# A change to a kernel

A Trainium2 kernel in raw Bass. Each change is traced through the code before it is run; then its result is given, and at the end why.

## The inputs

From the reference program:

~~~python
D_MODEL = 1024
BATCH = 1
SEQ = 256
DEPTH = 1
CHUNK = 64
N_MEM = 256
EPS = 1e-6
NEG_INF = -1e30
N_NORMS = 6
BRANCH_DIM = D_MODEL // 2
N_BRANCH = 3
HEAD_DIM = 64
A_Q_HEADS = BRANCH_DIM // HEAD_DIM
A_KV_HEADS = 2
A_GROUP = A_Q_HEADS // A_KV_HEADS
A_Q_DIM = A_Q_HEADS * HEAD_DIM
A_KV_DIM = A_KV_HEADS * HEAD_DIM
WINDOW = 128
WINDOW_CHUNKS = WINDOW // CHUNK
ATT_BLOCK = 128
SGU_CHUNK = 128
SGU_GROUPS = 4
SGU_DIM = BRANCH_DIM
SGU_GROUP_DIM = SGU_DIM // SGU_GROUPS
POOL_WINDOWS = (2, 4, 8, 16)
POOL_GROUPS = 4
POOL_DIM = BRANCH_DIM
POOL_GROUP_DIM = POOL_DIM // POOL_GROUPS
IN_SIZES = (A_Q_DIM, A_KV_DIM, A_KV_DIM, SGU_DIM, SGU_DIM, POOL_DIM, N_BRANCH * D_MODEL)
IN_DIM = A_Q_DIM + 2 * A_KV_DIM + 2 * SGU_DIM + POOL_DIM + N_BRANCH * D_MODEL
MEM_HEADS = 4
MEM_HEAD_DIM = 128
MEM_DIM = MEM_HEADS * MEM_HEAD_DIM
D_FF = 4 * D_MODEL
DEPTH_2 = 2
N_A = DEPTH_2 // 2
N_B = DEPTH_2 - N_A
N_HEADS = D_MODEL // HEAD_DIM
N_META = 16
BLOCK = 128
CONV_WIDTH = 3
def setup_inputs(seed=0):
    out = dict(first_inputs(seed))
    for name, value in second_inputs(seed + 1).items():
        if name != "x":
            out[name + "_2"] = value
    return out
def setup_inputs(seed=0):
    import zlib
    import numpy as np
    out = dict(_drawn_inputs(seed))
    spreads = {}
    factors = {'attn_sinks': 8.0,
     'norm_mix_g_2': 5.196,
     'norm_ffn_g_2': 4.959,
     'ffn_conv_b_2': 8.0,
     'rw_w1_2': 8.0,
     'rw_w2_2': 8.0,
     'rw_a0_2': 4.356,
     'rw_a1_2': 4.645,
     'rw_a2_2': 4.725,
     'rw_lnx_g_2': 64.0,
     'rw_lnx_b_2': 64.0,
     'kv_norm_g_2': 26.658,
     'final_norm_g_2': 8.082}
    for name, (base, spread) in spreads.items():
        noise = np.random.default_rng([zlib.crc32(name.encode()), seed]).standard_normal(out[name].shape)
        drawn = base * np.exp(spread * noise) if base else spread * noise
        out[name] = __import__('jax').numpy.asarray(drawn.astype(out[name].dtype))
    for name, factor in factors.items():
        out[name] = (out[name] * factor).astype(out[name].dtype)
    return out
~~~

## The kernel

This version passes the check below. Parts that the changes do not touch are left out, as marked.

~~~python
from contextlib import ExitStack
from dataclasses import dataclass
import numpy as np
import concourse.bass as bass
from concourse import mybir
ALU = mybir.AluOpType
ACT = mybir.ActivationFunctionType
F32 = mybir.dt.float32
AX_X = mybir.AxisListType.X
P = 128
D = 1024
KT = D // P
S = 256
META = 16
L = S + META
RING = 8
BLK = 8 * P
EPS = 1e-6
GN_EPS = 64e-5
NEG = -1e30
GB = 4
# ... lines 22 to 32 left out
FIRST = {}
_n = 0
for _name, _count in STREAM:
    FIRST[_name] = _n
# ... lines 37 to 46 left out
N_COLS = _n
CH = 64
LEVELS = (2, 4, 8, 16, 32)
NC = 5
def shape_constants():
# ... lines 52 to 54 left out
    parts = {
# ... lines 56 to 62 left out
        "causal0": np.concatenate([(h < t) & (t < META), (h <= t) & (t < META)], axis=1),
        "pairs": (h // 2 == t // 2) & (h > t),
        "pairs0": (h // 2 == t // 2) & (h > t) & (h < META),
        "ident64": h == t,
        "scan": np.tile(((np.arange(L) != 0) & (np.arange(L) % CH != META)).astype(np.float32), (P, 1)),
    }
    c2 = np.arange(2 * P)[None, :]
# ... lines 70 to 75 stand in the diff
    back[:16] = heads.transpose(2, 1, 0)
    parts["from_head"] = back.reshape(P, KT * P)
    parts["strict_neg"] = np.where(r < c, 0.0, NEG)
    parts["meta_rows"] = np.repeat(h < META, 8, axis=1)
    t = np.arange(16) + 1
    parts["inv_cnt"] = np.tile(np.concatenate([1.0 / np.minimum(t, w) for w in (2, 4, 8, 16)]), (P, 1))
    at, n = {}, 0
    for k, v in parts.items():
# ... lines 84 to 86 left out
CONSTS, CONST_AT = shape_constants()
class Chain:
    def __init__(self, eng, sem):
        self.eng, self.sem, self.n, self.loop = eng, sem, 0, None
    def __call__(self, ins):
        ins.then_inc(self.sem, 1)
        self.n += 1
        self.eng.wait_ge(self.sem, self.n if self.loop is None else self.loop * self.per + self.n)
# ... lines 95 to 99 left out
class Marks:
    def __init__(self, sem, names):
        self.sem, self.names, self.next = sem, names.split(), 0
    def reach(self, ins, name):
        assert self.names[self.next % len(self.names)] == name, (self.names[self.next], name)
        self.next += 1
        ins.then_inc(self.sem, 1)
    def wait(self, eng, name, it=None):
        n = self.names.index(name) + 1
        eng.wait_ge(self.sem, n if it is None else it * len(self.names) + n)
class Steps:
    def __init__(self, sem, steps):
        self.sem, self.at, n = sem, {}, 0
        for step in steps.split():
            name, count = step.split(":")
            self.at[name], n = n, n + int(count)
    def wait(self, eng, name, n=1):
        eng.wait_ge(self.sem, self.at[name] + n)
# ... lines 118 to 139 left out
        self.t, self.width, self.at = tensor, width, 0
# ... lines 141 to 152 left out
def program(nc, stream, x_t, mem_t, meta_t, cols_d, consts_d, sinks_d, ws_t, b_sp, w_pool,
            w1_d, a1_d, g1_d, w2_d, a2_d, g2_d, out_t):
    with ExitStack() as ctx:
        def sem(name):
            return ctx.enter_context(nc.semaphore(name))
        ring = ctx.enter_context(nc.sbuf_tensor("ring", [P, RING, BLK], F32))
# ... lines 159 to 161 left out
        small = ctx.enter_context(nc.sbuf_tensor("small", [P, 64], F32))
        rs = ctx.enter_context(nc.sbuf_tensor("rs", [P, L], F32))
        width = (212863 // 4) - (RING * BLK + CONSTS.shape[1] + N_COLS + KT * L + 64 + L) - 16
        width -= width % 8
        arena = ctx.enter_context(nc.sbuf_tensor("arena", [P, width], F32))
        ps = ctx.enter_context(nc.psum_tensor("ps", [P, 8, 512], F32))
        def const(name, rows=P):
            a, b = CONST_AT[name]
            return consts[0:rows, a:b]
        def col(name, k, rows=P):
            return cols[0:rows, COLS[name] + k:COLS[name] + k + 1]
        def col_wide(name, k, n, t):
            a = COLS[name] + k
            return cols[:, a:a + n].unsqueeze(2).to_broadcast([P, n, t])
        def over(a, n):
            return a.unsqueeze(1).to_broadcast([P, n, a.shape[1]])
        ident = const("ident")
# ... lines 179 to 196 left out
        lora_at = one.at
# ... lines 198 to 229 left out
        used = sem("blocks_used")
# ... lines 231 to 234 left out
        ev = {}
# ... lines 236 to 277 left out
        def product_at(y, i, p, more=1):
            bank, at = y.place[p]
# ... lines 280 to 285 left out
        def arrived(eng, b, it=None):
            v = 16 * (b // RING + 1)
            eng.wait_ge(landed[b % RING], v if it is None else it * 16 + v)
# ... lines 289 to 291 left out
        kkn, r_y = ar[:, 0], ar[:, 1]
        bb, k2 = bk[:, 0], bk[:, 1]
        vv, gg = two.take(KT, L), two.take(KT, L)
        lw_at = two.at
        lw = two.take(KT, L)
        s16a, s16b = two.take(L), two.take(L)
# ... lines 298 to 301 left out
        tw, ta, tg0, tg1 = two.take(L), two.take(L), two.take(L), two.take(L)
# ... lines 303 to 308 left out
        xm = [two.take(KT, L) for _ in range(3)]
# ... lines 310 to 314 left out
        en = two.take(KT, L)
# ... lines 316 to 377 left out
        four = Space(arena, width)
        ZW = L + (L - P) + META
# ... lines 380 to 382 left out
        assert four.at <= KT * L * 2 + 4 * L + F2 * L
        ZC = [0, L, L + L - P]
        for name in ("upq", "rw_r", "rw_k", "rw_v", "lora", "exp_kk", "exp_rk", "rw_o", "ffa_up", "ffa_down",
# ... lines 386 to 396 stand in the diff
            return t0, META if c == 0 else CH
        def levels_of(c):
            return LEVELS[:3] if c == 0 else LEVELS
# ... lines 400 to 402 left out
        u_ready, t_added = [sem(f"inv_u{i}") for i in range(2)], [sem(f"inv_added{i}") for i in range(2)]
        def past(c, more):
            return sum(len(levels_of(d)) + more for d in range(c % 2, c, 2))
# ... lines 406 to 410 left out
        o_ready, o_copied = sem("chunk_out"), sem("chunk_out_copied")
# ... lines 412 to 420 left out
        def take_wait(eng):
            eng.sem_inc(passed, 1)
        def gps(n, w=L):
            return ps[:, n, 0:w]
        def second_sync(sp):
            for i in range(4):
                sp.wait_ge(final, i + 1)
# ... lines 428 to 433 stand in the diff
                if k_mix > 1:
                    pe.wait_ge(mixed, k_mix)
                for k in range(KT):
                    if k_mix == 1 and k % 2 == 0:
                        pe.wait_ge(mix_part, k // 2 + 1)
                    last = mm(ps[0:m1 - m0, bank, 0:L], w[:, k, m0:m1], buf[:, k, :], k == 0, k == KT - 1)
                if mark:
                    pe2.reach(last, mark)
            lora_in(xm[0], w1s, 0, 64, 4, "w1", 1)
            lora_in(xm[1], a1s, 0, 64, 5, "a1", 2)
            pe.wait_ge(rooted, 9)
            lora_in(xm[2], g1s, 0, P, 6, None, 3)
            lora_in(xm[2], g1s, P, 160, 7, "g1", 3)
            pe.sem_inc(ev["rw_r"], GB)
            pe.sem_inc(ev["rw_k"], GB)
# ... lines 449 to 454 stand in the diff
                    j = j0 + n
                    pe.wait_ge(ev["lora"], j + 1)
                    o = gps(4 + j % GB)
                    last = mm(o, w[0:src.shape[0], n * P:(n + 1) * P], src, True, w_b is None)
                    if w_b is not None:
                        last = mm(o, w_b[0:32, n * P:(n + 1) * P], src_b, False, True)
                    last.then_inc(lora_mm, 1)
            act2m.wait(pe, "tg1")
            lora_out(w2s, tw[0:64, :], 0)
            pe.wait_ge(ev["rw_r"], GB + 8)
# ... lines 465 to 480 stand in the diff
            dve2.wait(pe, "kk_sq")
            to_heads(xx, 0, "kk_sum")
            lora_out(g2s, tg0[:, :], 16, g2t, tg1[0:32, :])
            pe.wait_ge(mixed, 6)
            dve2.wait(pe, "kk_inv")
# ... lines 486 to 513 stand in the diff
                mm(gps(bank), const("mean"), sqb[:, 0, :], True, False)
                pe.wait_ge(res_sq, 8 * i + 8)
                mm(gps(bank), const("mean"), sqb[:, 7, :], False, True).then_inc(summed, 1)
            def ffn(name, i, before):
                up, down = name + "_up", name + "_down"
                pe.sem_inc(ev[up], GB)
                pe.wait_ge(ev[before], GB + 6)
                tiles(up, FIRST[up], 2 * F2, hf, L, norm=lambda k: pe.wait_ge(res_scaled, 8 * i + k + 1),
# ... lines 522 to 527 left out
            pe.sem_inc(ev["sb_k"], GB)
            pe.wait_ge(ev["ffa_down"], 6)
            tiles("sb_k", FIRST["sb_k"], 2, hf, L, bank0=4, norm=lambda k: pe.wait_ge(res_scaled, 8 + k + 1),
# ... lines 531 to 534 left out
            pe.sem_inc(ev["sb_v"], GB)
            seven_products(pe, mm, "sb_v", lambda: pe.wait_ge(ev["sb_k"], GB + 8))
            pe.wait_ge(ev["sb_v"], GB + 6)
            pe.sem_inc(ev["sb_q"], GB)
# ... lines 539 to 547 left out
        def seven_products(pe, mm, name, second=None):
# ... lines 549 to 553 left out
            for i in range(y.i0, y.n):
# ... lines 555 to 558 left out
                for g, n in enumerate(y.groups):
                    b, done = y.block(i, g), 4 * y.group(i, g)
# ... lines 561 to 568 left out
                    for p in ORDER:
                        if p in (6, 7, 3):
                            pe.wait_ge(w_summed, done + {6: 2, 7: 3, 3: 4}[p])
                        bank = y.place[p][0]
# ... lines 573 to 585 left out
        def weight_sums(dve, tt, name, i, g):
            y = SEVEN[name]
            b, done = y.block(i, g), 4 * y.group(i, g)
# ... lines 589 to 600 left out
        def x_sums(link, tt, name, at=slice(None)):
# ... lines 602 to 607 left out
        def seven_vector(dve, tt, name, quads, then=None):
# ... lines 609 to 618 left out
        def chunk_tensor(pe, mm):
# ... lines 620 to 635 left out
            def slope(c):
                bank = 2 * (c % 2)
# ... lines 638 to 723 left out
            def answer(c):
# ... lines 725 to 730 left out
                for q in range(KT):
                    for p in range(2):
                        last = mm(ps[HALF[p], 5, q * CH:q * CH + w], uv[c % 2][:, q, p, :],
                                  gram[c][:, q, p, CH:CH + w], True, c == 0)
                    if c:
                        for p in range(2):
                            r = HALF[p]
# ... lines 738 to 743 stand in the diff
            grams(1)
            flip(0)
            flip(1)
# ... lines 747 to 810 left out
            solve(3)
            grow_y(4, 32)
            gain(3)
# ... lines 814 to 823 stand in the diff
            with eng.Fori(0, 2) as it:
                turn(2, it)
                turn(3, it)
            for t in range(6, 10):
                turn(t, None)
        def unit(eng, s, u, it):
            if u >= 0:
                eng.wait_ge(s, u + 1 if it is None else it * 2 + (u + 1))
# ... lines 832 to 873 left out
        def load_lora(act):
            for dst, src in ((w1s, w1_d), (a1s, a1_d), (g1s, g1_d), (w2s[0:64, :], w2_d), (a2s[0:64, :], a2_d),
                             (g2s, g2_d[0:P, :]), (g2t[0:32, :], g2_d[P:160, :])):
                act.dma_start(dst, src).then_inc(ld_l, 16)
        def second_scalar(act, link, f, root, squares_of_res):
            cp = nc.scalar.copy
            squares_of_res(xm[0], res, res_up, 0)
            root(6, L, which=9)
            pe2.wait(act, "w1")
            act2m.reach(f(tw[0:64, :], ps[0:64, 4, 0:L], ACT.Tanh), "tw")
            pe2.wait(act, "a1")
            act2m.reach(cp(ta[0:64, :], ps[0:64, 5, 0:L]), "ta")
# ... lines 886 to 891 stand in the diff
                    f(ep, cum, ACT.Exp).then_inc(decays_up, 1)
                    f(en, cum, ACT.Exp, scale=-1.0).then_inc(decays_up, 1)
                    f(epre, epre, ACT.Exp).then_inc(decays_up, 1)
                if j == 16:
                    dve2.wait(act, "kk_floor")
                    act2m.reach(f(s16a[0:16, :], s16a[0:16, :], ACT.Sqrt), "kk_root")
                act.wait_ge(lora_mm, j + 1)
                n, src = j % 8, gps(4 + j % GB)
                if j < 8:
                    ins = f(lw[:, n, :], src, ACT.Sigmoid, bias=col("w0", n))
                elif j < 16:
                    ins = f(bb[:, n, :], src, ACT.Sigmoid, bias=col("a0", n))
                else:
                    ins = cp(gg[:, n, :], src)
                ins.then_inc(ev["lora"], 1)
            for j in range(8):
# ... lines 908 to 919 stand in the diff
            root(7, L, which=11)
            for name in ("sb_k", "sb_v", "sb_q"):
                for i in range(SEVEN[name].i0, 4):
# ... lines 923 to 925 left out
            ffn_scalar(act, f, root, "ffb", 1, 12)
            residual_scalar(act, f, "ffb_down", ("fin_g", 0), seven=0)
            root(4, L, which=13)
        def residual_scalar(act, f, name, gain, seven):
            for j in range(KT):
# ... lines 931 to 933 left out
                f(sqb[:, j, :], res[:, j, :], ACT.Square).then_inc(res_sq, 1)
                f(hf[:, j, :], res[:, j, :], ACT.Copy, scale=col(gain[0], gain[1] + j)).then_inc(res_scaled, 1)
# ... lines 936 to 958 left out
        def chunk_scalar(act):
            f, cp = nc.scalar.activation, nc.scalar.copy
            def turn(c):
                if c < NC - 1:
# ... lines 963 to 965 left out
                    for p in range(2):
                        src = ps[:, 6 + p, :].rearrange("p (q j) -> p q j", q=KT)
                        if c:
                            ins = cp(low[c % 2][:, :, p, :], src)
                        else:
                            ins = f(low[0][:, :, p, :], src, ACT.Copy, scale=const("meta_rows")[:, 0:1])
                        ins.then_inc(low_copied, 1)
                act.wait_ge(turned, 2 * c + 2 if c < NC - 1 else 2 * c + 1)
                if c >= 2:
                    act.wait_ge(o_ready, c - 1)
                for p in range(2):
                    s_ = HALF[1 - p]
                    cp(uv[c % 2][s_, :, p, :], ps[s_, 5, :].rearrange("p (q j) -> p q j", q=KT)).then_inc(v_copied, 1)
            def keys(c):
# ... lines 980 to 984 left out
                cp(akv[c % 2], ps[:, 6, :].rearrange("p (q j) -> p q j", q=KT)).then_inc(akv_copied, 1)
            def upper(c):
                act.wait_ge(uu_ready, c + 1)
                cp(uv[c % 2][HALF[1], :, 1, :], ps[HALF[1], 4, :].rearrange("p (q j) -> p q j", q=KT)
                   ).then_inc(u_upper, 1)
            def answer(c):
                t0, w = span_of(c)
# ... lines 992 to 1002 stand in the diff
                unit(act, k_vt, u, it)
                unit(act, k_o, u - 2, it)
                nc.scalar.copy(vk2[:, b], ps[:, 7, 0:3 * P].rearrange("p (a b) -> p a b", a=3)).then_inc(k_vk, 1)
                unit(act, k_z, u, it)
                f(ee[b], ps[:, 2 * b:2 * b + 2, 0:ZW], ACT.Abs, scale=0.125).then_inc(k_abs, 1)
                unit(act, k_abs, u, it)
                f(ee[b], ee[b], ACT.Exp, scale=-1.0).then_inc(k_exp, 1)
                unit(act, k_exp, u, it)
                f(ee[b], ee[b], ACT.Ln, bias=one_c).then_inc(k_ln, 1)
            if 1 <= t <= 8:
                u, b = t - 1, (t - 1) % 2
                unit(act, k_arg, u, it)
# ... lines 1015 to 1020 stand in the diff
            link(tt(hn, res[:], col_wide("mix_g", 0, KT, L), ALU.mult))
            normed_to(hn, 9, L, 4)
            dve.wait_ge(normed, 2)
            for i in range(4):
                c = slice(2 * i, 2 * i + 2)
                link(tt(xx[:, c, :], hnp[:, c, 0:L], hn[:, c, :], ALU.subtract))
                for k in (2 * i, 2 * i + 1):
                    last = stt(out=xm[0][:, k, :], in0=xx[:, k, :], scalar=col("rw_mix", 8 + k), in1=hn[:, k, :],
                               op0=ALU.mult, op1=ALU.add)
                last.then_inc(mix_part, 1)
            dve.sem_inc(mixed, 1)
            for j, (which, buf) in enumerate(((4, 1), (5, 2), (0, 0), (2, 1), (3, 2)), 1):
                if j >= 3:
                    pe2.wait(dve, ("w1", "a1", "g1")[j - 3])
# ... lines 1035 to 1037 left out
                last.then_inc(mixed, 1)
            dve.wait_ge(mixed, 6)
            take("rw_r", FIRST["rw_r"], 8, r_y, L)
            dve.wait_ge(ev["lora"], GB + 8)
            link(ts(lw, lw, -float(np.exp(-0.5)), None, ALU.mult))
            for q in range(KT):
                ins = v.tensor_tensor_scan(cum[:, q, :], const("scan"), lw[:, q, :], 0.0, ALU.mult, ALU.add)
            link(ins)
            tt(epre, cum, lw, ALU.subtract).then_inc(decays_summed, 1)
# ... lines 1047 to 1050 left out
            pe2.wait(dve, "kk_sum")
            dve2.reach(ts(s16a[0:16, :], ps[0:16, 0, 0:L], 1e-24, None, ALU.max), "kk_floor")
            act2m.wait(dve, "kk_root")
            dve2.reach(v.reciprocal(s16a[0:16, :], s16a[0:16, :]), "kk_inv")
            dve.wait_ge(ev["lora"], GB + 16)
            link(stt(out=hnp[:, :, 0:L], in0=bb, scalar=-1.0, in1=col_wide("k_a", 0, KT, L), op0=ALU.add,
                     op1=ALU.mult))
# ... lines 1058 to 1073 stand in the diff
            stt(out=kkn, in0=kkn, scalar=-1.0, in1=epre, op0=ALU.mult, op1=ALU.mult)
# ... lines 1075 to 1102 stand in the diff
                    tt(res[:, j, :], res[:, j, :], gps(j % GB), ALU.add).then_inc(ev[name], 1)
            def quads_to_res(name, i, which, queries=False):
                y = SEVEN[name]
                q = QUADS[name][i % 2]
# ... lines 1107 to 1127 left out
                dve.wait_ge(used, y.block(i + 1))
# ... lines 1129 to 1139 left out
            def quads_scaled(name, i, dst):
# ... lines 1141 to 1145 left out
                dve.wait_ge(used, y.block(i + 1))
                dve.wait_ge(p1_kept, y.pair(i) + 1)
                link(tt(u2, p1, product_at(y, i, 6), ALU.add))
                tt(quarters[:, 2, :], p1, product_at(y, i, 2), ALU.add)
                link(tt(uv, two(7), over(u2, 2), ALU.add))
                tt(quarters[:, 0:4:3, :], uv, two(4), ALU.add)
# ... lines 1152 to 1158 stand in the diff
            seven_vector(dve, tt, "rw_o", lambda i: quads_to_res("rw_o", i, 0))
            inverse_root(10, L)
            ffn_vector(dve, link, tt, stt, "ffa", 0)
# ... lines 1162 to 1166 left out
            for j in range(2):
                dve.wait_ge(used, FIRST["sb_k"] + j + 1)
                tt(kT[:, j, :], gps(4 + j), rs[:, 0:L], ALU.mult).then_inc(ev["sb_k"], 1)
# ... lines 1170 to 1187 left out
            for i in range(4):
                part = hf[:, 2 * i:2 * i + 2, META:L]
                tt(part, part, over(rs[:, META:L], 2), ALU.mult).then_inc(final, 1)
        def ffn_vector(dve, link, tt, stt, name, layer):
# ... lines 1192 to 1194 left out
            def pair(m, it=None):
                add = (lambda x: x) if it is None else (lambda x: it * 8 + x)
                addp = (lambda x: x) if it is None else (lambda x: it * 4 + x)
                for s in (2 * m, 2 * m + 1):
                    dve.wait_ge(used, add(b + s + 1))
                    tt(uu[:, s % 4, :], gps(s % GB), rs[:, 0:L], ALU.mult).then_inc(ev[name + "_up"], 1)
                for s in (2 * m, 2 * m + 1):
                    dve.wait_ge(ffc, add(layer * 2 * F2 + s + 1))
                    for back, tap in ((1, 1), (2, 0)):
# ... lines 1204 to 1206 left out
                        ins = stt(out=c, in0=uu[:, s % 4, 0:L - back], scalar=w, in1=c, op0=ALU.mult,
# ... lines 1208 to 1210 left out
                        else:
                            ins.then_inc(conv_done, 1)
                dve.wait_ge(conv_done, add(layer * 2 * F2 + 2 * m + 2))
                dve.wait_ge(ffs, addp(layer * F2 + m + 1))
                dst = act2[:, m, :] if it is None else act2[:, bass.ds(it * 4 + m, 1), :]
                tt(dst, cu[:, (2 * m) % 4, :], cu[:, (2 * m + 1) % 4, :], ALU.mult).then_inc(ffm, 1)
# ... lines 1217 to 1222 left out
                link.leave(5)
            weight_sums(dve, tt, name + "_down", 0, 0)
            for m in (20, 21):
# ... lines 1226 to 1232 stand in the diff
            def grams(c):
                for hq in range(2):
                    dve.wait_ge(gram_ready, 2 * c + hq + 1)
                    for p in range(2):
                        tt(gram[c][:, 4 * hq:4 * hq + 4, p, :],
                           ps[:, 4 + 2 * hq + p, :].rearrange("p (q j) -> p q j", q=4),
                           over(const("causal" if c else "causal0"), 4), ALU.mult).then_inc(gram_masked, 1)
            def slope(c):
                dve.wait_ge(slope_ready, c + 1)
                if c >= 2:
                    dve.wait_ge(u_ready[c % 2], past(c, 1))
                tt(ysb[c % 2], blocks(2 * (c % 2)), over(const("pairs" if c else "pairs0"), KT),
                   ALU.mult).then_inc(y_masked[c % 2], 1)
                dve.wait_ge(y_masked[c % 2], past(c, 1) + 1)
                tt(tm[c % 2], ysb[c % 2], ident, ALU.add).then_inc(t_added[c % 2], 1)
            def flip(c):
                dve.wait_ge(u_ready[c % 2], past(c, 1) + 1)
                tt(tmt[c], blocks(2 * (c % 2)), ident, ALU.add).then_inc(t_added[c % 2], 1)
            def grow_y(c, m):
                li = LEVELS.index(m)
                dve.wait_ge(y_ready[c % 2], past(c, 0) + li + 1)
                dve.wait_ge(u_ready[c % 2], past(c, 1) + li + 1)
                tt(ysb[c % 2], blocks(2 * (c % 2)), over(const(f"level{m}"), KT), ALU.mult).then_inc(y_masked[c % 2], 1)
            def grow_u(c, m):
                li = LEVELS.index(m)
                dve.wait_ge(u_ready[c % 2], past(c, 1) + li + 2)
# ... lines 1259 to 1334 left out
            recall(3)
            grow_u(4, 16)
            lower(3)
# ... lines 1338 to 1345 stand in the diff
            if t <= 7:
                b = t % 2
                unit(dve, k_abs, t, it)
                unit(dve, k_w, t - 2, it)
                z = ps[:, 2 * b:2 * b + 2, 0:ZW]
                for a, w in diag:
                    stt(out=zs[b][:, :, a:a + w], in0=z[:, :, a:a + w], scalar=0.125,
# ... lines 1353 to 1355 left out
                ts(ll[b], z, 0.125, 0.0, ALU.mult, ALU.max).then_inc(k_zr, 1)
# ... lines 1357 to 1360 left out
            if t <= 7:
                unit(dve, k_ln, t, it)
                unit(dve, k_zr, t, it)
                stt(out=ll[b], in0=ll[b], scalar=-1.0, in1=ee[b], op0=ALU.mult,
                    op1=ALU.subtract).then_inc(k_l1, 1)
# ... lines 1366 to 1370 left out
            if t >= 2:
                u = t - 2
                unit(dve, k_o, u, it)
                dst = oT[:, u, :] if it is None else oT[:, bass.ds(it * 2 + u, 1), :]
# ... lines 1375 to 1433 left out
        def _(pe):
            def mm(out, lhs, rhs, start=True, stop=True):
                return nc.tensor.matmul(out, lhs, rhs, start=start, stop=stop)
            def tiles(name, b0, n, rhs, t, j0=0, norm=None, bank0=0, after=None):
                e = ev[name]
                def body(s, it=None):
                    b, j = b0 + s, j0 + s
                    arrived(pe, b, it)
                    pe.wait_ge(e, j + 1 if it is None else it * RING + (j + 1))
                    for k in range(KT):
                        if callable(norm) and s == 0:
                            norm(k)
                        elif norm and s == 0:
                            slice_done(norm_part, normed, norm, k)
                        last = mm(ps[:, bank0 + j % GB, 0:t], ring[:, b % RING, k * P:(k + 1) * P], rhs[:, k, :],
                                  k == 0, k == KT - 1)
                    last.then_inc(used, 1)
                turns = n // RING if n >= 2 * RING else 0
                head = n - turns * RING
                for s in range(head):
                    body(s)
                    if s == 0 and after:
                        after()
                if turns:
                    with pe.Fori(0, turns) as it:
                        for s in range(head, head + RING):
                            body(s, it)
# ... lines 1461 to 1493 left out
            pe.sem_inc(ev["gate"], GB)
            tiles("gate", FIRST["in"] + 18, 8, h, S)
# ... lines 1496 to 1506 left out
            tiles("gate", FIRST["in"] + 26, 16, h, S, j0=8)
# ... lines 1508 to 1553 left out
            for u in range(24):
# ... lines 1555 to 1558 left out
                src = (ya, yb, yc)[u % 3]
# ... lines 1560 to 1684 left out
        def _(act):
            link = Chain(act, act_chain)
            f = nc.scalar.activation
            def root(bank, t, scale=1.0, which=0):
                act.wait_ge(summed, which)
                f(rs[:, 0:t], ps[:, bank, 0:t], ACT.Sqrt, bias=eps_c, scale=scale).then_inc(rooted, 1)
# ... lines 1691 to 1703 left out
            for j in range(4, 18):
# ... lines 1705 to 1708 left out
                src = ps[:, j % GB, 0:S]
# ... lines 1710 to 1744 left out
            for g in range(4):
                last = f(yc[:, g, :], ps[:, 2 + g // 2, (g % 2) * S:(g % 2 + 1) * S], ACT.Copy,
                         scale=col("pool_scale", g))
# ... lines 1748 to 1752 left out
            def squares_of_y(name, n, t, g, sc, sqv=None, ybuf=None, n0=0, seven=False):
                for j in range(n):
# ... lines 1755 to 1757 left out
                    ins = f(sq2(sqv)[:, j, :], sq2(ybuf, 1)[:, j, :], ACT.Square)
# ... lines 1759 to 1773 left out
            def square(dst, src):
                f(dst, src, ACT.Square).then_inc(tail_act.sem, 1)
# ... lines 1776 to 1794 left out
            for e in range(8):
                act.wait_ge(mm_m, e // 4 + 1)
                ins = f(msc[:, e, :], ps[:, 4 + e // 2, (e % 2) * 256:(e % 2) * 256 + 256], ACT.Exp,
                        bias=small[:, 16 + e:17 + e], scale=128 ** -0.5, accum_out=small[:, 24 + e:25 + e])
# ... lines 1799 to 1815 left out
            def scaled_hf(hh):
                for k in range(KT):
                    tail_dve.wait(act, ("res_ym0", "res_ym1")[hh], k // 4 + 1)
                    f(h[:, k, HALVES[hh]], xr[:, k, HALVES[hh]], ACT.Copy,
                      scale=col("g_norm", 32 + k)).then_inc(tail_act.sem, 1)
# ... lines 1821 to 1845 left out
        def _(dve):
            link = Chain(dve, dve_chain)
            v = nc.vector
            tt, stt, ts = v.tensor_tensor, v.scalar_tensor_tensor, v.tensor_scalar
# ... lines 1850 to 1860 left out
            def normed_to(dst, which, t, n):
                inverse_root(which, t)
                for i in range(4):
                    part = dst[:, 2 * i:2 * i + 2, :]
# ... lines 1865 to 1892 left out
            for r in range(2):
# ... lines 1894 to 1898 left out
                for q in range(8 // per):
                    ins = stt(out=sc[:, per * q:per * q + per, :],
# ... lines 1901 to 1937 left out
            for u in range(24):
# ... lines 1939 to 1943 left out
                src, g = ps[:, u % GB, 0:S], gates[:, 8 * br + n, :]
# ... lines 1945 to 2143 left out
    both = lambda w: w.reshape(*w.shape[:-1], 2, F2, P).swapaxes(-3, -2).reshape(w.shape)
    up2 = both(a["ffn_up_2"])
    parts = {
        "in": blocks_of(w_in), "branch": pair(br), "out": blocks_of(a["w_out"][0]),
        "mem_kv": blocks_of(a["w_kv_mem"][0]), "mem_q": blocks_of(a["w_q_mem"][0]), "mem_o": pair(mem_o),
        "up": blocks_of(a["w_up"][0]), "down": deep_blocks(a["w_down"][0], 4),
        "rw_r": blocks_of(a["rw_wr_2"][0]), "rw_k": blocks_of(a["rw_wk_2"][0]),
        "rw_v": blocks_of(a["rw_wv_2"][0]), "rw_o": blocks_of(a["rw_wo_2"][0]),
# ... lines 2152 to 2162 left out
    g1 = a["rw_g1_2"][0]
    wide = lambda w: np.ascontiguousarray(w.reshape(KT, P, -1).transpose(1, 0, 2))
    ins = {
        "stream": stream, "x_t": feature_tiles(a["x"][0]), "mem_t": feature_tiles(a["mem"][0]),
        "meta_t": feature_tiles(a["meta_tokens_2"]), "cols": np.ascontiguousarray(cols),
        "consts": CONSTS, "sinks": np.tile(a["attn_sinks"], (P, 1)),
        "ws_t": np.ascontiguousarray(a["w_spatial"][0].transpose(2, 0, 1)),
        "b_sp": a["b_spatial"][0].reshape(1, 512),
# ... lines 2171 to 2182 left out
~~~

## The check

Each version is built for the chip and then run in the instruction-level simulator with its race detector on. The run must end, and the outputs must be finite and agree with the reference within bounds. A version can fail by a data race, a semaphore race, a deadlock, NaN or inf, wrong values, a read of memory that it has not written, or a refusal by the build. The simulator fills memory that was never written with NaN and refuses most reads of bytes that still belong to an earlier tile. The race detector takes semaphore waits and drains, with what follows from them, as order. Queue order serves between TensorE's matmuls and transposes, except in the row-tile case below; on another engine it does not order a compute instruction's write after an earlier compute instruction's read, whatever the distance. It also counts as data races, when nothing orders them, two engines on one PSUM bank and 32-partition quadrant, reads included; two matmuls from different row tiles of one tiling mode into one bank and quadrant; and two Pool instructions in which different Q7 cores both read or both write the same 16 partitions, the cores being counted from each operand's start partition. A wait on an engine's compute instruction covers its earlier compute instructions. Most reads of SBUF or PSUM bytes last written under another tensor's name are refused, padding included.

## Change 1, to the kernel above

~~~diff
--- before.py
+++ after.py
@@ -70,6 +70,7 @@
     parts["att1"] = np.where(((r < 64) & (c2 >= 192)) | ((r >= 64) & (c2 < 64)), NEG, 0.0)
     for m in LEVELS:
         parts[f"level{m}"] = (h // (2 * m) == t // (2 * m)) & (h % (2 * m) >= m) & (t % (2 * m) < m)
+    parts["centre"] = (r == c) - (r // CH == c // CH) / CH
     heads = (2 * np.arange(KT)[None, :, None] + r[:, :, None] // 64) == np.arange(16)[None, None, :]
     parts["to_head"] = heads.reshape(P, KT * 16)
     back = np.zeros((P, KT, P))
@@ -386,11 +387,23 @@
                      "sb_k", "sb_v", "sb_q", "sb_o", "ffb_up", "ffb_down"):
             ev[name] = sem("ev_" + name)
         ld_l = sem("ld_lora")
-        mixed, mix_part, gated, centred_sq = sem("mixed"), sem("mixed_slices"), sem("gated"), sem("centred_squares")
-        lora_mm, head_mm, lnx, y_root = sem("lora_mm"), sem("head_mm"), sem("lnx"), sem("y_root")
-        pe2 = Marks(sem("time_mix_pe"), "w1 a1 g1 kk_sum rk_sum y_sum yv_sum")
-        act2m = Marks(sem("time_mix_act"), "tw ta tg tg1 kk_root")
-        dve2 = Marks(sem("time_mix_dve"), "kk_sq kk_floor kk_inv rk kkn rk_kept mu var y_inv")
+        mixed, mix_part, gated = sem("mixed"), sem("mixed_slices"), sem("gated")
+        lora_mm, head_mm = sem("lora_mm"), sem("head_mm")
+        pe2 = Marks(sem("time_mix_pe"), "heads_turned w1 a1 g1 kk_sum rk_sum")
+        act2m = Marks(sem("time_mix_act"), "tw ta tg tg1 heads_kept kk_root")
+        dve2 = Marks(sem("time_mix_dve"), "heads_scaled kk_sq kk_floor kk_inv rk kkn rk_kept")
+        y_pe = Steps(sem("y_pe"), "centred_a:4 sum_a:1 spread_a:4 centred_b:1 sum_b:1 spread_b:1")
+        y_act = Steps(sem("y_act"), "squared_a:4 root_a:1 squared_b:1 root_b:1")
+        y_dve = Steps(sem("y_dve"), "gated_a:4 var_a:1 inv_a:1 gated_b:1 var_b:1 inv_b:1")
+        TA, TB = META + CH * (NC - 2), CH
+        PART_A, PART_B = slice(0, TA), slice(TA, L)
+        BANK_A, SPREAD_A = (2, 3, 0, 1), (2, 3, 7, 6)
+        rkv, y_sq = en, k2
+        head_at = lora_at + KT * (64 + 64 + 160) + 4 * D + 5 * KT * L + KT * NC
+        assert head_at + 6 * P <= width
+        def scaled_heads(n):
+            return (arena[:, head_at + n * P:head_at + (n + 1) * P] if n < 6 else rs[:, (n - 6) * P:(n - 5) * P])[0:16, :]
+        heads_by_gain = xm[2][:, 0, 0:KT * 16].rearrange("p (n h) -> p n h", n=KT)
         HALF = [slice(0, CH), slice(CH, P)]
         def span_of(c):
             t0 = 0 if c == 0 else META + CH * (c - 1)
@@ -428,6 +441,10 @@
                 sp.dma_start(out_t[:, 2 * i:2 * i + 2, :], hf[:, 2 * i:2 * i + 2, META:L]).then_inc(stored, 16)
             sp.wait_ge(stored, 16 * 4)
         def second_tensor(pe, mm, tiles, total):
+            dve2.wait(pe, "heads_scaled")
+            for n in range(KT):
+                last = nc.tensor.transpose(ps[0:16, n // 4, (n % 4) * P:(n % 4 + 1) * P], heads_by_gain[:, n, :], ident)
+            pe2.reach(last, "heads_turned")
             total(6, xm[0], KT, L, "r1", squares=(0, 5))
             pe.wait_ge(ld_l, 16 * 7)
             def lora_in(buf, w, m0, m1, bank, mark, k_mix):
@@ -449,6 +466,7 @@
             pe.sem_inc(ev["rw_v"], GB)
             pe.sem_inc(ev["lora"], GB)
             pe.wait_ge(mixed, 4)
+            act2m.wait(pe, "heads_kept")
             tiles("rw_r", FIRST["rw_r"], 8, xm[0], L)
             def lora_out(w, src, j0, w_b=None, src_b=None):
                 for n in range(KT):
@@ -465,16 +483,14 @@
             pe.wait_ge(mixed, 5)
             tiles("rw_k", FIRST["rw_k"], 8, xm[1], L)
             lora_out(a2s, ta[0:64, :], 8)
-            def to_heads(src, bank, mark, done=None):
+            def to_heads(src, bank, mark):
                 for n in range(KT):
-                    if done is not None:
-                        pe.wait_ge(done, n + 1)
                     last = mm(ps[0:16, bank, 0:L], const("to_head")[:, n * 16:(n + 1) * 16], src[:, n, :],
                               n == 0, n == KT - 1)
                 pe2.reach(last, mark)
-            def from_heads(src, name, j0=0):
-                for n in range(KT):
-                    pe.wait_ge(ev[name], j0 + n + 1)
+            def from_heads(src, name, n0=0, n1=KT):
+                for n in range(n0, n1):
+                    pe.wait_ge(ev[name], n + 1)
                     mm(gps(4 + n % GB), const("from_head")[0:16, n * P:(n + 1) * P], src[0:16, :]
                        ).then_inc(head_mm, 1)
             pe.wait_ge(ev["rw_k"], GB + 8)
@@ -486,28 +502,40 @@
             pe.wait_ge(ev["lora"], GB + 24)
             pe.sem_inc(ev["exp_kk"], GB)
             from_heads(s16a, "exp_kk")
-            tiles("rw_v", FIRST["rw_v"], 8, xm[2], L)
             pe.wait_ge(ev["exp_kk"], GB + 8)
             dve2.wait(pe, "rk")
             to_heads(hnp[:, :, 0:L], 5, "rk_sum")
+            tiles("rw_v", FIRST["rw_v"], 4, xm[2], L)
+            dve2.wait(pe, "rk_kept")
+            pe.sem_inc(ev["exp_rk"], GB)
+            from_heads(s16b, "exp_rk", 0, 4)
+            tiles("rw_v", FIRST["rw_v"] + 4, 3, xm[2], L, j0=4)
+            from_heads(s16b, "exp_rk", 4, 6)
+            tiles("rw_v", FIRST["rw_v"] + 7, 1, xm[2], L, j0=7)
+            from_heads(s16b, "exp_rk", 6, 8)
             pe.wait_ge(ev["rw_v"], GB + 8)
-            dve2.wait(pe, "rk_kept")
+            pe.wait_ge(ev["exp_rk"], GB + 8)
             chunk_tensor(pe, mm)
-            pe.wait_ge(o_copied, NC)
-            to_heads(r_y, 4, "y_sum")
-            dve2.wait(pe, "mu")
-            from_heads(s16a, "exp_kk", 8)
-            to_heads(lw, 0, "yv_sum", centred_sq)
-            dve2.wait(pe, "y_inv")
-            from_heads(s16a, "exp_kk", 16)
-            pe.wait_ge(ev["exp_kk"], GB + 24)
-            pe.sem_inc(ev["exp_rk"], GB)
-            from_heads(s16b, "exp_rk")
+            def first_outputs(j, part, freed, g0, slices):
+                b = FIRST["rw_o"] + j
+                if g0 == 0:
+                    arrived(pe, b)
+                for k in range(KT):
+                    if j == 0:
+                        pe.wait_ge(gated, g0 + k // slices + 1)
+                    last = mm(ps[:, j, part], ring[:, b % RING, k * P:(k + 1) * P], bb[:, k, part],
+                              k == 0, k == KT - 1)
+                if freed:
+                    last.then_inc(used, 1)
+            first_outputs(0, PART_A, False, 0, 2)
+            y_dve.wait(pe, "inv_b")
+            for n in range(KT):
+                last = mm(ps[:, 5, n * TB:(n + 1) * TB], scaled_heads(n), s16a[0:16, PART_B])
+            last.then_inc(y_pe.sem, 1)
+            first_outputs(1, PART_A, False, 0, 2)
+            for j in range(2):
+                first_outputs(j, PART_B, True, 4, 4)
             pe.sem_inc(ev["rw_o"], GB)
-            def gated_slice(k):
-                if k % 2 == 0:
-                    pe.wait_ge(gated, k // 2 + 1)
-            tiles("rw_o", FIRST["rw_o"], 2, bb, L, norm=gated_slice)
             seven_products(pe, mm, "rw_o")
             def total_of(i, bank):
                 pe.wait_ge(sq_added, i + 1)
@@ -738,6 +766,12 @@
                             last = mm(ps[r, 5, q * CH:q * CH + w], states[(c - 1) % 2][r, q, :],
                                       ar[r, 1, q, t0:t0 + w], False, True)
                 last.then_inc(o_ready, 1)
+            def centre_a(i):
+                if i == 0:
+                    pe.wait_ge(o_copied, NC - 1)
+                for n in (2 * i, 2 * i + 1):
+                    last = mm(ps[:, BANK_A[i], (n % 2) * TA:(n % 2 + 1) * TA], const("centre"), r_y[:, n, PART_A])
+                last.then_inc(y_pe.sem, 1)
             grams(0)
             slope(0)
             slope(1)
@@ -814,10 +848,34 @@
             answer(3)
             grow_u(4, 32)
             turn(4)
+            centre_a(0)
+            centre_a(1)
             keys(4)
+            pe.wait_ge(t_added[0], past(4, 2) + 2 + len(levels_of(4)))
+            centre_a(2)
+            centre_a(3)
             recall(4)
+            y_act.wait(pe, "squared_a", 4)
+            for n in range(KT):
+                last = mm(ps[0:16, 7, 0:TA], const("to_head")[:, n * 16:(n + 1) * 16], y_sq[:, n, PART_A],
+                          n == 0, n == KT - 1)
+            last.then_inc(y_pe.sem, 1)
             solve(4)
             answer(4)
+            y_dve.wait(pe, "inv_a")
+            for n in range(KT):
+                last = mm(ps[:, SPREAD_A[n // 2], (n % 2) * TA:(n % 2 + 1) * TA], scaled_heads(n), s16a[0:16, PART_A])
+                if n % 2:
+                    last.then_inc(y_pe.sem, 1)
+            pe.wait_ge(o_copied, NC)
+            for n in range(KT):
+                last = mm(ps[:, 0, n * TB:(n + 1) * TB], const("centre"), r_y[:, n, PART_B])
+            last.then_inc(y_pe.sem, 1)
+            y_act.wait(pe, "squared_b")
+            for n in range(KT):
+                last = mm(ps[0:16, 4, 0:TB], const("to_head")[:, n * 16:(n + 1) * 16], y_sq[:, n, PART_B],
+                          n == 0, n == KT - 1)
+            last.then_inc(y_pe.sem, 1)
         def stick_units(eng, turn):
             turn(0, None)
             turn(1, None)
@@ -886,6 +944,10 @@
             pe2.wait(act, "g1")
             act2m.reach(f(tg0, ps[:, 6, 0:L], ACT.Sigmoid), "tg")
             act2m.reach(f(tg1[0:32, :], ps[0:32, 7, 0:L], ACT.Sigmoid), "tg1")
+            pe2.wait(act, "heads_turned")
+            for n in range(KT):
+                last = cp(scaled_heads(n), ps[0:16, n // 4, (n % 4) * P:(n % 4 + 1) * P])
+            act2m.reach(last, "heads_kept")
             for j in range(24):
                 if j == 8:
                     act.wait_ge(decays_summed, 1)
@@ -908,12 +970,6 @@
                 act.wait_ge(used, FIRST["rw_v"] + j + 1)
                 cp(vv[:, j, :], gps(j % GB)).then_inc(ev["rw_v"], 1)
             chunk_scalar(act)
-            dve2.wait(act, "var")
-            f(s16a[0:16, :], s16a[0:16, :], ACT.Sqrt).then_inc(y_root, 1)
-            for n in range(KT):
-                act.wait_ge(ev["exp_kk"], GB + 16 + n + 1)
-                ins = f(kkn[:, n, :], kkn[:, n, :], ACT.Identity, scale=col("lnx_g", n), bias=col("lnx_b", n))
-                ins.then_inc(lnx, 1)
             residual_scalar(act, f, "rw_o", ("ffn_g", 0), seven=1)
             ffn_scalar(act, f, root, "ffa", 0, 10)
             residual_scalar(act, f, "ffa_down", ("kv_g", 0), seven=0)
@@ -992,11 +1048,29 @@
                 act.wait_ge(o_ready, c + 1)
                 cp(ar[:, 1, :, t0:t0 + w], ps[:, 5, :].rearrange("p (q j) -> p q j", q=KT)[:, :, 0:w]
                    ).then_inc(o_copied, 1)
+            def squared_a(i):
+                y_pe.wait(act, "centred_a", i + 1)
+                f(y_sq[:, 2 * i:2 * i + 2, PART_A], ps[:, BANK_A[i], 0:2 * TA].rearrange("p (n t) -> p n t", n=2),
+                  ACT.Square).then_inc(y_act.sem, 1)
+            def root(name, part):
+                y_dve.wait(act, "var_" + name)
+                f(s16a[0:16, part], s16a[0:16, part], ACT.Sqrt).then_inc(y_act.sem, 1)
             for c in range(NC):
                 turn(c)
+                if c == NC - 1:
+                    squared_a(0)
+                    squared_a(1)
                 keys(c)
+                if c == NC - 1:
+                    squared_a(2)
+                    squared_a(3)
                 upper(c)
+                if c == NC - 1:
+                    root("a", PART_A)
                 answer(c)
+            y_pe.wait(act, "centred_b")
+            f(y_sq[:, :, PART_B], ps[:, 0, :].rearrange("p (n t) -> p n t", n=KT), ACT.Square).then_inc(y_act.sem, 1)
+            root("b", PART_B)
         def stick_scalar(act, f, t, it):
             if t <= 7:
                 u, b = t, t % 2
@@ -1015,6 +1089,8 @@
                 f(ee[b], zs[b], ACT.Exp).then_inc(k_w, 1)
         def second_vector(dve, link, v, tt, stt, ts, inverse_root, residual, normed_to, take):
             cpv = v.tensor_copy
+            dve2.reach(tt(heads_by_gain, const("to_head").rearrange("p (n h) -> p n h", n=KT),
+                          col_wide("lnx_g", 0, KT, 16), ALU.mult), "heads_scaled")
             dve.wait_ge(sqd, 5)
             link(v.memset(hnp[:, :, 0:1], 0.0))
             hn = hnp[:, :, 1:L + 1]
@@ -1058,16 +1134,14 @@
             link(stt(out=k2, in0=hnp[:, :, 0:L], scalar=1.0, in1=k2, op0=ALU.add, op1=ALU.mult))
             link(tt(hnp[:, :, 0:L], r_y, k2, ALU.mult))
             dve2.reach(tt(hnp[:, :, 0:L], hnp[:, :, 0:L], col_wide("r_k", 0, KT, L), ALU.mult), "rk")
-            def heads_times(dst, src, name, mm0, op=ALU.mult, ext=None):
-                for n in range(KT):
-                    dve.wait_ge(head_mm, mm0 + n + 1)
-                    tt(dst[:, n, :], src[:, n, :], gps(4 + n % GB), op).then_inc(ev[name], 1)
-                    if ext is not None:
-                        ext(n)
-            heads_times(kkn, kkn, "exp_kk", 0)
+            for n in range(KT):
+                dve.wait_ge(head_mm, n + 1)
+                tt(kkn[:, n, :], kkn[:, n, :], gps(4 + n % GB), ALU.mult).then_inc(ev["exp_kk"], 1)
             dve.wait_ge(ev["exp_kk"], GB + 8)
             dve2.reach(tt(bb, kkn, bb, ALU.mult), "kkn")
             dve2.wait(dve, "kkn")
+            pe2.wait(dve, "rk_sum")
+            dve2.reach(cpv(s16b[0:16, :], ps[0:16, 5, 0:L]), "rk_kept")
             dve.wait_ge(decays_up, 3)
             tt(bb, bb, en, ALU.mult)
             tt(k2, k2, en, ALU.mult)
@@ -1075,28 +1149,45 @@
             v.tensor_copy(dec, ep[:, :, META - 1:L:CH])
             link(tt(r_y, r_y, ep, ALU.mult))
             dve.sem_inc(scan_fed, 1)
-            pe2.wait(dve, "rk_sum")
-            dve2.reach(cpv(s16b[0:16, :], ps[0:16, 5, 0:L]), "rk_kept")
-            chunk_vector(dve, link, v, tt, cpv)
-            dve.wait_ge(o_copied, NC)
-            pe2.wait(dve, "y_sum")
-            dve2.reach(ts(s16a[0:16, :], ps[0:16, 4, 0:L], 1.0 / 64, None, ALU.mult), "mu")
-            def square(n):
-                dve.wait_ge(ev["exp_kk"], GB + 8 + n + 1)
-                tt(lw[:, n, :], kkn[:, n, :], kkn[:, n, :], ALU.mult).then_inc(centred_sq, 1)
-            heads_times(kkn, r_y, "exp_kk", 8, ALU.subtract, square)
-            pe2.wait(dve, "yv_sum")
-            dve2.reach(ts(s16a[0:16, :], ps[0:16, 0, 0:L], 1.0 / 64, GN_EPS, ALU.mult, ALU.add), "var")
-            dve.wait_ge(y_root, 1)
-            dve2.reach(v.reciprocal(s16a[0:16, :], s16a[0:16, :]), "y_inv")
-            heads_times(kkn, kkn, "exp_kk", 16)
-            heads_times(r_y, vv, "exp_rk", 24)
-            dve.wait_ge(lnx, 8)
-            dve.wait_ge(ev["exp_rk"], GB + 8)
-            for i in range(4):
-                c = slice(2 * i, 2 * i + 2)
-                link(tt(kkn[:, c, :], kkn[:, c, :], r_y[:, c, :], ALU.add))
-                tt(bb[:, c, :], kkn[:, c, :], gg[:, c, :], ALU.mult).then_inc(gated, 1)
+            for n in range(KT):
+                dve.wait_ge(head_mm, KT + n + 1)
+                dve.wait_ge(ev["rw_v"], GB + n + 1)
+                tt(rkv[:, n, :], vv[:, n, :], gps(4 + n % GB), ALU.mult).then_inc(ev["exp_rk"], 1)
+                dve.wait_ge(ev["exp_rk"], GB + n + 1)
+                dve.wait_ge(ev["lora"], GB + 24)
+                stt(out=rkv[:, n, :], in0=rkv[:, n, :], scalar=col("lnx_b", n), in1=gg[:, n, :], op0=ALU.add,
+                    op1=ALU.mult)
+            def gate(name, src, part, ns):
+                tt(kkn[:, ns, part], src, gg[:, ns, part], ALU.mult).then_inc(y_dve.sem, 1)
+            def variance(name, bank, part, t):
+                y_pe.wait(dve, "sum_" + name)
+                ts(s16a[0:16, part], ps[0:16, bank, 0:t], 1.0 / 64, GN_EPS, ALU.mult, ALU.add).then_inc(y_dve.sem, 1)
+            def inverse(name, part):
+                y_act.wait(dve, "root_" + name)
+                v.reciprocal(s16a[0:16, part], s16a[0:16, part]).then_inc(y_dve.sem, 1)
+            def outputs(src, part, ns):
+                link(tt(kkn[:, ns, part], kkn[:, ns, part], src, ALU.mult))
+                tt(bb[:, ns, part], kkn[:, ns, part], rkv[:, ns, part], ALU.add).then_inc(gated, 1)
+            def gate_a(i):
+                y_pe.wait(dve, "centred_a", i + 1)
+                gate("a", ps[:, BANK_A[i], 0:2 * TA].rearrange("p (n t) -> p n t", n=2), PART_A, slice(2 * i, 2 * i + 2))
+            def outputs_a(i):
+                y_pe.wait(dve, "spread_a", i + 1)
+                outputs(ps[:, SPREAD_A[i], 0:2 * TA].rearrange("p (n t) -> p n t", n=2), PART_A, slice(2 * i, 2 * i + 2))
+            chunk_vector(dve, link, v, tt, cpv, gate_a, variance, inverse)
+            outputs_a(0)
+            y_pe.wait(dve, "centred_b")
+            y_act.wait(dve, "squared_b")
+            gate("b", ps[:, 0, :].rearrange("p (n t) -> p n t", n=KT), PART_B, slice(0, KT))
+            outputs_a(1)
+            variance("b", 4, PART_B, TB)
+            outputs_a(2)
+            inverse("b", PART_B)
+            outputs_a(3)
+            y_pe.wait(dve, "spread_b")
+            for i in range(2):
+                outputs(ps[:, 5, 4 * TB * i:4 * TB * (i + 1)].rearrange("p (n t) -> p n t", n=4), PART_B,
+                        slice(4 * i, 4 * i + 4))
             def add_to_res(name, i):
                 for j in range(2):
                     dve.wait_ge(used, FIRST[name] + j + 1)
@@ -1152,7 +1243,7 @@
                 link(tt(quarters[:, 1, :], uv[:, 0, :], product_at(y, i, 5), ALU.add))
                 part = dst[:, 2 * i:2 * i + 2, :]
                 tt(part, part, over(rs[:, 0:L], 2), ALU.mult).then_inc(ev[name], 2)
-            dve.wait_ge(gated, 4)
+            dve.wait_ge(gated, 6)
             x_sums(link, tt, "rw_o")
             weight_sums(dve, tt, "rw_o", 1, 0)
             add_to_res("rw_o", 0)
@@ -1226,7 +1317,7 @@
                 pair(m)
             dve.wait_ge(ffm, layer * (2 + F2) + 2 + F2)
             x_sums(link, tt, name + "_down", slice(10, 11))
-        def chunk_vector(dve, link, v, tt, cpv):
+        def chunk_vector(dve, link, v, tt, cpv, gate_a, variance, inverse):
             def blocks(bank):
                 return ps[:, bank, :].rearrange("p (q j) -> p q j", q=KT)
             ident = over(const("ident64"), KT)
@@ -1338,8 +1429,14 @@
             grow_y(4, 32)
             gain(3)
             grow_u(4, 32)
+            gate_a(0)
+            gate_a(1)
             recall(4)
+            gate_a(2)
+            gate_a(3)
             lower(4)
+            variance("a", 7, PART_A, TA)
+            inverse("a", PART_A)
         def stick_vector(dve, t, it, v, tt, stt, ts, cpv):
             diag = [(ZC[i], min(P, L - i * P)) for i in range(3)]
             rest = [(P, L), (L + P, L + P + META)]
~~~

### Trace

1. The hunks, in order.
- Constants: `parts["centre"]`, [128,128], so CONSTS grows by 128 columns and `width` shrinks by 128.
- Names: new Marks lists; Steps `y_pe`, `y_act`, `y_dve`; TA=208, TB=64; BANK_A, SPREAD_A; aliases `rkv=en`, `y_sq=k2`; `scaled_heads` in arena and `rs`; `heads_by_gain` in `xm[2]`.
- `second_tensor` start: eight transposes into banks 0 and 1, mark "heads_turned".
- `rw_r` waits for "heads_kept".
- `to_heads` and `from_heads` lose or change arguments.
- `rw_v` tiles interleave with `from_heads(s16b, ...)`; old y sums go; `first_outputs` writes banks 0 and 1, spread_b writes bank 5.
- `centre_a`, then the tail of `chunk_tensor`: banks 2,3,0,1, sum 7, spreads 2,3,7,6, centred_b bank 0, sum_b bank 4.
- ACT: `heads_kept` copies; old root and lnx go; `squared_a`, `root`, squared_b.
- DVE: heads_scaled; rk_kept moves; rkv loop; gate, variance, inverse, outputs; `gated` reaches 6.
- `chunk_vector` gains the gate_a, variance and inverse calls.

2. Does the mark order hold? PE reaches heads_turned, w1, a1, g1, kk_sum, rk_sum. ACT reaches tw, ta, tg, tg1, heads_kept, kk_root. DVE reaches heads_scaled, kk_sq, kk_floor, kk_inv, rk, kkn, rk_kept. All three match their strings, so the assert in `reach` is met.

3. Do the Steps counts hold?
- PE: centre_a gives 1..4, sum_a 5, spread_a 6..9, centred_b 10, sum_b 11, spread_b 12.
- ACT: squares 1..4, root_a 5, squared_b 6, root_b 7.
- DVE: gates 1..4, var_a 5, inv_a 6, gate_b 7, var_b 8, inv_b 9.

Each producer issues in the listed order, so these close.

4. Is `heads_by_gain` overwritten too early? The mixing step j=2 writes `xm[2]` with no `pe2.wait`. The transposes stand before `total(6, ...)` on PE, whose sum feeds `root(6, L, which=9)`, and `normed_to(hn, 9, L, 4)` waits for that root. A wait on the later PE instruction covers the transposes. Closed on that side. The initial write into `xm[2]` precedes `dve.wait_ge(sqd, 5)`; what the first phase still reads there lies in left-out lines. The placement of `head_at` and the assert on `width` likewise depend on left-out sizes.

5. Are the transposes and copies legal? fp32 [128,16] to [16,128], four per bank at 128 columns, fills 512 columns. ACT reads banks 0 and 1 after heads_turned, and `act2m.wait(pe, "heads_kept")` stands before `rw_r` uses banks 0..3. `scaled_heads(6)` and `(7)` use rs columns 0..255 of 272; DVE's norm reads of rs come before mix_part, then w1, then ACT. Closed.

6. Can the rw_v interleave deadlock? Tiles 0..3 use banks 0..3. `from_heads` 0..3 use banks 4..7 with exp_rk at GB. DVE n=0 waits head_mm 9 and rw_v GB+1, both already issued. `from_heads` n=4 waits exp_rk 5, met after DVE n=0. Tile 7 waits rw_v 8, met after tile 3 is copied. Last: n=7 waits exp_rk 8, met after n=3. No cycle. Writing rkv over `en` follows `link(tt(r_y, r_y, ep, ALU.mult))`, whose wait covers the earlier reads of en. Any other overlay on en is left out.

7. Do the PART_A writes hit live chunk data? `centre_a(0)` waits o_copied 4, so chunks 0..3 of r_y are complete. `squared_a` writes k2 columns 0..207 and `gate_a` writes kkn columns 0..207 after the centred_a matmuls, which cover earlier PE reads. Chunk 4 reads columns 208..271. Closed.

8. Banks 0 and 1 for `centre_a(2)` and `(3)`: the threshold is past(4,2)+2+5 = (3+2)+(5+2)+7 = 19, which matches slope, flip and five levels for chunk 4. DVE issues grow_u(4,32) before gate_a(0), so no cycle. Sum_a in bank 7 follows recall(4) with a wait on ACT only; the bank of DVE's recall read is in left-out lines, so this stays open.

9. Is bank 0 free when `centred_b` is written? Its former readers are squared_a(2), covered by `y_act.wait(pe, "squared_a", 4)`, and gate_a(2), covered by `y_dve.wait(pe, "inv_a")`. Closed. The width is 8*64 = 512 columns, one bank.

10. Is bank 0 free again when `first_outputs(0, PART_A, False, 0, 2)` writes `ps[:, 0, 0:208]`? Centred_b has two readers: ACT's squared_b (`ps[:, 0, :]`) and DVE's `gate("b", ps[:, 0, :]...)`. PE waits for squared_b before sum_b, so the ACT reader closes.

For the DVE reader, PE's waits after centred_b are squared_b, the block's arrival, and for k=0 `pe.wait_ge(gated, g0 + k // slices + 1)` = 1. DVE issues:
- `outputs_a(0)`, which brings `gated` to 1;
- waits for centred_b and squared_b;
- `gate("b", ps[:, 0, :]...)`;
- `outputs_a(1)`, which brings `gated` to 2.

So `gated` reaches 1 before gate b is issued. Matmuls k=0 and k=1 need only 1, and the first has start=True. Only k=2 needs 2, which does follow gate b. The wait for inv_b comes after the whole of this first_outputs call.

11. Could another wait order it? The Trainium skill's PSUM page says a TensorE write and a VectorE read on the same bank and quadrant at once collide, to be semaphore-guarded by bank. Sum_b writes bank 4 and waits for ACT only. ACT's squared_b waits for centred_b, not for gate b. DVE's own waits order centred_b before its read, not its read before the next write. No printed increment by or after gate b is awaited before k=0. The two accesses overlap in columns 0..207 on all quadrants. The suspicion stands.

12. The rest, briefly. first_outputs(1) writes bank 1 after gated 4 and inv_b. Spread_b in bank 5 follows o_copied 5. Sum_b in bank 4 is read by `variance("b", 4, ...)` before inv_b. PART_B outputs raise gated to 5 and 6, which match g0=4 with k//4. `add_to_res` needs both used increments, given by the PART_B calls. These close.

13. Weighing: the arithmetic (centre, gain times inverse, bias folded into rkv) matches the old group norm. The certain fault is the missing order between DVE's gate_b read of bank 0 and the first two rw_o matmuls into it. The detector reports it on any schedule, since no wait supplies the order; wrong values would only follow. Open matters in left-out lines (head_at space, the bank of recall) rank below it. The forecast is a data race on PSUM bank 0.

Verdict before the run: it fails with a data race (chance of passing: 4 in 100).

### Result

The version failed with a data race.

~~~text
PsumBankConflict: PSUM bank conflict (core 0): Activation READ(ps) and the earlier DVE READ(ps) both use PSUM bank 2, partitions 0-31, and nothing orders them: the earlier instruction is DVE instruction #664 and engine Activation is only synchronized with DVE instructions through #660.
Prior Instruction I-9841 : DVE TensorTensor wait:S[y_pe]>=1 out=[dt.float32@arena_set:[[38376, 128], [272, 2], [1, 208]]] in=[dt.float32@ps_set+1024:[[4096, 128], [1, 416]], dt.float32@arena_set+10880:[[38376, 128], [272, 2], [1, 208]]] op=AluOpType.mult  update:S[y_dve]++1
Current Instruction I-7884 : ACT Activation wait:S[y_pe]>=1 out=[dt.float32@arena_set+6528:[[38376, 128], [272, 2], [1, 208]]] in=[dt.float32@ps_set+1024:[[4096, 128], [1, 416]], 0, 1, 0] func=ActivationFunctionType.Square  update:S[y_act]++1
~~~

## Trying a fix

The message names two reads of PSUM bank 2: ACT's Square from `squared_a(0)` and DVE's multiply from `gate_a(0)`, instruction #664. Both wait only for `S[y_pe]>=1`, so they follow `centre_a(0)` but not each other; ACT is synchronized with DVE only through #660. The change's two `y_pe.wait(..., "centred_a", i + 1)` lines leave all four BANK_A pairs so. A repair must order each pair. DVE first serves best: PE's existing wait for "squared_a" then also covers DVE's `recall(4)` before sum_a writes bank 7. Part b has DVE wait for "squared_b", so PE may overwrite bank 0 in `first_outputs` before gate b has read it, as step 10 found. Turning that order round, too, makes PE's "squared_b" wait cover both readers.

~~~diff
--- before.py
+++ after.py
@@ -1051,4 +1051,5 @@
             def squared_a(i):
                 y_pe.wait(act, "centred_a", i + 1)
+                y_dve.wait(act, "gated_a", i + 1)
                 f(y_sq[:, 2 * i:2 * i + 2, PART_A], ps[:, BANK_A[i], 0:2 * TA].rearrange("p (n t) -> p n t", n=2),
                   ACT.Square).then_inc(y_act.sem, 1)
@@ -1070,4 +1071,5 @@
                 answer(c)
             y_pe.wait(act, "centred_b")
+            y_dve.wait(act, "gated_b")
             f(y_sq[:, :, PART_B], ps[:, 0, :].rearrange("p (n t) -> p n t", n=KT), ACT.Square).then_inc(y_act.sem, 1)
             root("b", PART_B)
@@ -1178,5 +1180,4 @@
             outputs_a(0)
             y_pe.wait(dve, "centred_b")
-            y_act.wait(dve, "squared_b")
             gate("b", ps[:, 0, :].rearrange("p (n t) -> p n t", n=KT), PART_B, slice(0, KT))
             outputs_a(1)
~~~

Each square now follows the gate on its bank, and PE's waits for the squares cover both readers. No count changes. ACT's `keys(4)` comes before `squared_a(2)`, so DVE's `recall(4)` should be served; gate b no longer waits for the square that waits for it, so no cycle shows. The remaining risk is a cycle through left-out waits of `recall` or `turn`, or a later race or wrong value that the first fault hid. Chance of passing: 77 in 100.

The patched version passed the check.

The run confirms that the patched version passes the check; it was not run on a chip. The patch cures the bank 2 fault: DVE gates first, then ACT squares, for all four pairs and for part b. Each pair needs some order; the one chosen also holds ACT's squares behind DVE's earlier work, such as `grow_u(4, 32)` and `recall(4)`. Of the change, only DVE's wait for "squared_b" is taken out. The two part b hunks were never tested alone, and no run reported the bank 0 gap, so that mend rests on the code. That `recall(4)` should be served was a guess at left-out lines; the run ended without a deadlock.

## Why change 1 failed

Two engines on one PSUM bank and quadrant conflict, reads included. The rule comes from the stated check, and the Trainium skill's PSUM page agrees. Before the change, DVE alone read the y sums and centred the values, and ACT's root took its input from SBUF, so no bank of the norm had two readers.

A chip is exposed too: that page measured ScalarE read with VectorE read raising `PSUM_COLLISION`, mostly with wrong data, when the accesses overlap in time.

The trace in hindsight. The outcome was reached by a wrong cause: steps 10 and 11 decided on DVE's `gate("b", ...)` against PE in bank 0, while the message names ACT against DVE in bank 2. No step compared `squared_a` with `gate_a`. Step 7 closed only their writes.

Step 13 is false in "The forecast is a data race on PSUM bank 0": the reported bank is 2. Its "The detector reports it on any schedule" is false as well: this run reported the bank 2 conflict and not that one. Step 10 is false in "Only k=2 needs 2": `k // 2 + 1` gives 2 for k = 2 and k = 3.

The bank 0 finding is a second gap in the printed code, not reported by the run. The patched version does not have it: ACT waits for "gated_b" before its square, and PE already waits for "squared_b" before `first_outputs(0, ...)`. In the same way PE's wait for "squared_a" now follows DVE's `recall(4)`, so the order that step 8 left open before sum_a is supplied. The doubts of steps 4 and 6 rest on left-out lines; the patched version passed with them as they were.

To carry over. When a change gives one PSUM bank and quadrant two readers on different engines, check that one reader is ordered after the other, directly or through other waits, and not merely after the same matmul. Check too that the next matmul into that bank and quadrant is ordered after both.
